# A change to a kernel

A Trainium2 kernel in raw Bass. Each change is traced through the code before it is run; then its result is given, and at the end why.

## The inputs

From the reference program:

~~~python
D_MODEL = 1024
BATCH = 1
SEQ = 256
DEPTH = 2
GRID_W = 64
CTX_LEN = 256
NORM_EPS = 1e-6
ROPE_THETA = 10000.0
Q_BLOCK = 128
GDN_HEADS = 8
GDN_DK = 64
GDN_DV = 64
GDN_CONV = 5
GDN_CHUNK = 64
GDN_QK_W = GDN_HEADS * GDN_DK
GDN_V_W = GDN_HEADS * GDN_DV
MLA_HEADS = 8
MLA_NOPE = 64
MLA_ROPE = 32
MLA_V = 64
MLA_Q_LORA = 256
MLA_KV_LORA = 128
NA_HEADS = 8
NA_DIM = 64
NA_WIN_H = 8
NA_WIN_W = 16
NA_W = NA_HEADS * NA_DIM
GQA_HEADS = 8
GQA_KV_HEADS = 2
GQA_DIM = 64
D_FF = -(-(8 * D_MODEL) // (3 * 256)) * 256
EVEN_SPLITS = (2 * GDN_QK_W + GDN_V_W, GDN_V_W, 2 * GDN_HEADS, 2 * GDN_HEADS, MLA_Q_LORA, MLA_KV_LORA, MLA_ROPE)
ODD_SPLITS = (NA_W, NA_W, NA_W, GQA_HEADS * GQA_DIM, GQA_KV_HEADS * GQA_DIM, GQA_KV_HEADS * GQA_DIM)
IN_EVEN = sum(EVEN_SPLITS)
IN_ODD = sum(ODD_SPLITS)
MIX_EVEN = GDN_V_W + MLA_HEADS * MLA_V
MIX_ODD = NA_W + GQA_HEADS * GQA_DIM
N_EVEN = (DEPTH + 1) // 2
N_ODD = DEPTH // 2
HEAD_DIM = 64
ATTN_WIDTH = D_MODEL // 2
KV_HEADS = 2
def setup_inputs(seed=0):
    out = dict(first_inputs(seed))
    for name, value in second_inputs(seed + 1).items():
        if name != "x":
            out[name + "_2"] = value
    return out
def setup_inputs(seed=0):
    import zlib
    import numpy as np
    out = dict(_drawn_inputs(seed))
    spreads = {}
    factors = {'mla_q_norm': 4.703,
     'mla_kv_norm': 2.98,
     'na_rpb': 12.351,
     'gqa_q_norm': 4.458,
     'gqa_k_norm': 4.477,
     'conv_ln_b_2': 4.665,
     'gdn_out_norm': 2.921}
    for name, (base, spread) in spreads.items():
        noise = np.random.default_rng([zlib.crc32(name.encode()), seed]).standard_normal(out[name].shape)
        drawn = base * np.exp(spread * noise) if base else spread * noise
        out[name] = jnp.asarray(drawn.astype(out[name].dtype))
    for name, factor in factors.items():
        out[name] = (out[name] * factor).astype(out[name].dtype)
    return out
~~~

## The kernel

This version passes the check below. Parts that the changes do not touch are left out, as marked.

~~~python
from contextlib import ExitStack
from dataclasses import dataclass
import concourse.bass as bass
from concourse import mybir
import numpy as np
F32 = mybir.dt.float32
I32 = mybir.dt.int32
ALU = mybir.AluOpType
ACT = mybir.ActivationFunctionType
AX = mybir.AxisListType.X
P = 128
D = 1024
KT = D // P
S = 256
T2 = 2 * S
# ... lines 16 to 21 left out
HEADS = 8
# ... lines 23 to 28 left out
def columns(width, start=0):
    return [list(range(start + P * i, start + P * (i + 1))) for i in range(width // P)]
EVEN_ODD = [0, 2, 4, 6, 1, 3, 5, 7]
# ... lines 32 to 34 left out
def paired(start):
    return [list(range(start + 64 * i, start + 64 * i + 64)) + list(range(start + 64 * (i + 4), start + 64 * (i + 4) + 64))
            for i in range(4)]
def pack_tiles(w, tiles, rows=None):
    rows = np.arange(w.shape[0]) if rows is None else rows
    out = []
    for t in tiles:
        t = np.array(t)
        b = np.zeros((len(rows), P), np.float32)
        b[:, t >= 0] = w[rows][:, t[t >= 0]]
        out.append(b.reshape(-1, P, P))
    return np.concatenate(out)
# ... lines 47 to 56 left out
def weight_blocks(x):
    out = []
    mods = [pack_rows(x["w_mod"][i], columns(2048, 2048 * n)) for i in range(2) for n in range(3)]
    out.append(mods[0])
    out.append(pack_tiles(x["w_in_even"][0], even_in_columns()))
    out += mods[1:5]
    kv = x["mla_w_kv_up"][0]
    out.append(pack_tiles(x["mla_w_q_up"][0], [list(range(96 * h, 96 * h + 96)) + [-1] * 32 for h in range(HEADS)]))
    out.append(pack_tiles(kv, [[128 * h + i for h in (2 * j, 2 * j + 1) for i in range(64)] for j in range(4)]))
    out.append(pack_tiles(kv, [[128 * h + 64 + i for h in (2 * j, 2 * j + 1) for i in range(64)] for j in range(4)]))
    out.append(pack_tiles(x["w_out_even"][0], columns(D)))
    out.append(np.zeros((-sum(len(a) for a in out) % CB, P, P), np.float32))
    out.append(mods[5])
# ... lines 70 to 79 stand in the diff
            out.append(pack_tiles(x["w_out_odd"][0], columns(D), rows))
        out.append((in_quarters, interleaved)[i](pack_tiles(x["w_ffn_gate"][i], columns(FF)), pack_tiles(x["w_ffn_up"][i], columns(FF)), KT))
        out.append(pack_tiles(x["w_ffn_down"][i], columns(D)))
    for i in range(2):
        w = x["w_in_2"][i]
        o = [0, 512, 640, 768, 1792, 1856, 1872, 2384]
        out.append(pack_tiles(w, columns(512, o[6])))
        out.append(pack_tiles(w, columns(256, o[7])))
        out.append(pack_rows(w, [list(range(o[5], o[5] + 16)) + [-1] * 112]))
        out.append(pack_tiles(w, [list(range(o[4], o[4] + 64)) * 2]))
# ... lines 90 to 98 left out
        rows = np.concatenate([np.array(t) for t in paired(0)] + [np.arange(512, 1024)])
# ... lines 100 to 170 left out
    at, out = 0, {}
# ... lines 172 to 199 left out
class Counter:
    def __init__(self, sem):
        self.sem, self.n = sem, 0
    def reserve(self, k):
        b = self.n
        self.n += k
        return b
def need(eng, deps):
    for sig, count in deps:
        if count > 0:
            eng.wait_ge(sig.sem, count)
class Plan:
    ENGINES = ("sync", "gpsimd", "scalar", "vector", "tensor")
    def __init__(self, nc, ctx, const_at, vector_at, n_blocks):
# ... lines 214 to 221 left out
        self.psum = ctx.enter_context(nc.psum_tensor("banks", [P, 8, 512], F32))
# ... lines 223 to 227 left out
    def sbuf(self, name, n, dt=F32):
        return self.ctx.enter_context(self.nc.sbuf_tensor(name, [P, n], dt))[:, :]
    def counter(self, name):
        if name not in self.counters:
            self.counters[name] = Counter(self.ctx.enter_context(self.nc.semaphore(name)))
        return self.counters[name]
    def c(self, name):
        at, n = self.const_at[name]
        return self.const[:, at:at + n]
    def v(self, name):
        at, n = self.vector_at[name]
        return self.vec[:, at:at + n]
    def bank(self, n, width=512):
        return self.psum[:, n, 0:width]
    def next_blocks(self, n, done):
        first = self.taken
        self.taken += n
        for c in range(first // CB, self.taken // CB + 1):
            self.last_use[c] = done
        return first
    def block(self, i, n=1):
        return self.ring[:, i // CB % RING, i % CB * P:(i % CB + n) * P]
    def arrived(self, pe, i):
        c = i // CB
        if c > self.seen_chunk:
            pe.wait_ge(self.chunk_arrived[c % RING].sem, 16 * (c // RING + 1))
            self.seen_chunk = c
    def add(self, **programs):
        self.programs.append(programs)
    def in_turn(self, eng, name):
        sig = self.steps[name]
        def step(ins):
            sig.n += 1
            ins.then_inc(sig.sem, 1)
            eng.wait_ge(sig.sem, sig.n)
            return ins
        return step
def matmul_stage(K, n_m, n_k, rhs, T, evac, deps, who=None, k_ready=None, rows=None, banks=(0, 1, 2, 3), squares=False):
    who = who or (lambda m: "scalar")
    made, out = K.counter("products"), {e: K.counter(f"taken_out_by_{e}") for e in ("scalar", "vector")}
    b = made.reserve(n_m)
    after = []
# ... lines 270 to 275 left out
    sb = added.reserve(n_m - 1) if squares else 0
# ... lines 277 to 310 left out
    K.add(tensor=tensor, scalar=taker("scalar"), vector=sum_squares if squares else taker("vector"))
# ... lines 312 to 317 left out
def token_stage(K, n_k, width, lhs, n_t, evac, deps, banks=(0, 1, 2, 3)):
    made, out = K.counter("products"), K.counter("taken_out_by_scalar")
# ... lines 320 to 322 left out
    def tensor(pe):
        need(pe, deps)
        for k in range(n_k):
            K.arrived(pe, first + k * n)
            for t in range(n_t):
                mm = pe.matmul(K.bank(banks[t], width), lhs(k, t), K.block(first + k * n, n)[:, 0:width], start=(k == 0), stop=(k == n_k - 1))
        mm.then_inc(made.sem, 1)
    def scalar(act):
        act.wait_ge(made.sem, b + 1)
        for t in range(n_t):
            evac(act, t, K.bank(banks[t], width)).then_inc(out.sem, 1)
    K.add(tensor=tensor, scalar=scalar)
    return [(out, e + n_t)]
def scale_stage(K, groups, T, lhs, scale, apply, deps, eps="eps", n_apply=None, src_ready=None, sums=None):
    squared, summed, rooted, applied = (K.counter(n) for n in ("squared", "summed", "rooted", "applied"))
    n = 1 if sums is not None else sum(len(g) for g in groups)
    sq, su, ro = squared.reserve(n if sums is None else 0), summed.reserve(n), rooted.reserve(len(groups))
# ... lines 340 to 368 left out
    def vector(dve):
        step = K.in_turn(dve, "vector")
        for g in range(len(groups)):
            dve.wait_ge(rooted.sem, ro + g + 1)
            r = K.inverse[:, g % 2, 0:T]
            step(dve.reciprocal(r, K.root[:, g % 2, 0:T]))
            apply(dve, g, r, lambda ins: ins.then_inc(applied.sem, 1))
    K.add(scalar=scalar, tensor=tensor, vector=vector)
    return applied, ap, [(applied, ap + (n_apply or len(groups)))]
def modulated_norm(K, h, T, lo, gain, shift, out, deps, src_ready=None):
    shifted = K.counter("shifted")
    b = shifted.reserve(KT)
    halves = range(lo // S, 2) if T == T2 or lo else range(2)
    def apply(dve, g, r, emit):
        for k in range(KT):
            for hf in halves:
                o = hf * S - lo
                ins = dve.scalar_tensor_tensor(out=out[:, k, o:o + S], in0=h[:, k, hf * S:hf * S + S], scalar=gain(k, hf), in1=r[:, o:o + S], op0=ALU.mult, op1=ALU.mult)
            emit(ins)
    applied, ap, ready = scale_stage(K, [[h[:, k, lo:lo + T] for k in range(KT)]], T, K.c("ones"), 1.0 / D, apply, deps, n_apply=KT, src_ready=src_ready)
    if shift is None:
        return (lambda k: [(applied, ap + k + 1)]), ready
    def scalar(act):
        for k in range(KT):
            act.wait_ge(applied.sem, ap + k + 1)
            for hf in halves:
                o = hf * S - lo
                ins = act.activation(out[:, k, o:o + S], out[:, k, o:o + S], ACT.Identity, bias=shift(k, hf))
            ins.then_inc(shifted.sem, 1)
    K.add(scalar=scalar)
    return (lambda k: [(shifted, b + k + 1)]), [(shifted, b + KT)]
def residual(K, h, T, lo, y, gain, deps):
    halves = range(lo // S, 2)
    def apply(dve, g, r, emit):
# ... lines 403 to 413 left out
    applied, ap, ready = scale_stage(K, [[y[:, k, 0:T] for k in range(KT)]], T, K.c("ones"), 1.0 / D, apply, deps, n_apply=KT, sums=K.sums[:, 0:T])
    return ready, lambda k: [(applied, ap + k + 1)]
class Modulation:
    def __init__(self, K, layer, n, silu, mod, product_bank, turned_bank, row=None):
        self.K, self.layer, self.n, self.silu, self.mod = K, layer, n, silu, mod
        self.banks = product_bank, turned_bank
        self.sig = [K.counter(x) for x in ("mod_product", "mod_kept", "mod_turned", "mod_added")]
        self.at = [x.reserve(1 if i else KT) for i, x in enumerate(self.sig)]
# ... lines 422 to 434 left out
    def keep(self, act):
# ... lines 436 to 438 left out
        act.activation(self.row, self.K.bank(self.banks[0]), ACT.Copy).then_inc(self.sig[1].sem, 1)
# ... lines 440 to 444 left out
    def add(self, dve):
        need(dve, self.after(2))
        bias = self.K.v("b_mod").rearrange("p (l n j m) -> p l n j m", l=2, n=3, j=4)[:, self.layer, self.n]
        two = self.K.bank(self.banks[1]).rearrange("p (m j c x) -> p j m c x", m=4, j=4, c=2)[:, :, :, :, 0]
        out = self.mod[:, self.layer, 16 * self.n:16 * self.n + 16, :].rearrange("p (j m) c -> p j m c", j=4)
        dve.tensor_tensor(out=out, in0=two, in1=bc(bias, 3, 2), op=ALU.add).then_inc(self.sig[3].sem, 1)
def first_norm(K, h, piece, gains, gain, shift, out, tokens_ready, rest_of_constants):
    counts = {"n_square": KT, "n_sum": 1, "n_root": 1, "n_inverse": 1, "n_unit": KT, "n_gains": 1, "n_by_scalar": KT // 2, "n_by_vector": KT // 2}
    sg = {n: K.counter(n) for n in counts}
    at = {n: sg[n].reserve(c) for n, c in counts.items()}
    r = K.inverse[:, 0, :]
    halves = lambda k: [(out[:, k, hf * S:hf * S + S], gain(k, hf), shift(k, hf)) for hf in range(2)]
    def tensor(pe):
        piece.product(pe, 0, 4)
        for k in range(KT):
            pe.wait_ge(sg["n_square"].sem, at["n_square"] + k + 1)
            mm = pe.matmul(K.bank(5), K.c("ones"), out[:, k, :], start=(k == 0), stop=(k == KT - 1))
        mm.then_inc(sg["n_sum"].sem, 1)
        piece.product(pe, 4, KT)
        piece.turn(pe)
    def scalar(act):
        need(act, tokens_ready)
        for k in range(KT):
            act.activation(out[:, k, :], h[:, k, :], ACT.Square).then_inc(sg["n_square"].sem, 1)
        act.wait_ge(sg["n_sum"].sem, at["n_sum"] + 1)
        act.activation(r, K.bank(5), ACT.Sqrt, bias=K.c("eps"), scale=1.0 / D).then_inc(sg["n_root"].sem, 1)
# ... lines 471 to 478 left out
    def vector(dve):
        dve.wait_ge(sg["n_root"].sem, at["n_root"] + 1)
        dve.reciprocal(r, r).then_inc(sg["n_inverse"].sem, 1)
# ... lines 482 to 486 left out
        gains(dve, K.in_turn(dve, "vector")).then_inc(sg["n_gains"].sem, 1)
# ... lines 488 to 493 left out
    K.add(tensor=tensor, scalar=scalar, vector=vector)
    return lambda k: [(sg[("n_by_vector", "n_by_scalar")[k % 2]], at[("n_by_vector", "n_by_scalar")[k % 2]] + k // 2 + 1)]
def gain_stage(K, deps, todo):
    sig = K.counter("gains")
    b = sig.reserve(1)
    def vector(dve):
        need(dve, deps)
        todo(dve, K.in_turn(dve, "vector")).then_inc(sig.sem, 1)
    K.add(vector=vector)
    return [(sig, b + 1)]
@dataclass
class Round:
    q: object
    k: object
    v: object
# ... lines 509 to 515 stand in the diff
    sg = {x: K.counter(x) for x in names}
    at = {x: sg[x].reserve(c) for x, c in names.items()}
    by = [i % 4 == 3 for i in range(n)]
    kept = [K.counter("turned_out_by_scalar"), K.counter("turned_out_by_vector")]
    kept_at = [kept[v].reserve(1) + 1 for v in by]
    prob, probT, small, spread = buf
    maximum, total, inverse = small[:, 0:4], small[:, 4:8], small[:, 8:12]
    def hit_kept(eng, i):
        eng.wait_ge(kept[by[i]].sem, kept_at[i])
    def take(eng, i):
        r, j = divmod(i, 2)
        nk = rounds[r].n // P
        eng.wait_ge(sg["turned"].sem, at["turned"] + i + 1)
        if r >= 2:
            eng.wait_ge(sg["weighed"].sem, at["weighed"] + r - 1)
        o, ps = probT[:, i % 4, 0:nk, :], K.bank(4 + j, rounds[r].n).rearrange("p (k n) -> p k n", k=nk)
        ins = eng.tensor_copy(o, ps) if by[i] else eng.activation(o, ps, ACT.Copy)
        ins.then_inc(kept[by[i]].sem, 1)
    def tensor(pe):
        need(pe, deps)
        def score(r):
            x = rounds[r]
            ps = [K.bank((2 * r + j) % 4, x.n) for j in range(2)]
# ... lines 539 to 545 left out
            for j in range(2 if x.bias else 0):
                b = x.bias(j)
                w = b.shape[-1]
                pe.matmul(ps[j][:, x.n - w:x.n], K.c(x.place), b, start=False, stop=True).then_inc(sg["scores"].sem, 1)
        def turn(r):
            for j in range(2):
# ... lines 552 to 557 left out
                mm.then_inc(sg["turned"].sem, 1)
# ... lines 559 to 566 left out
        def weigh(r):
# ... lines 568 to 571 left out
            nk = rounds[r].n // P
# ... lines 573 to 585 left out
    def scalar(act):
        def exponent(i):
            x = rounds[i // 2]
            act.wait_ge(sg["maxima"].sem, at["maxima"] + i + 1)
            if i >= 4:
                act.wait_ge(sg["turned"].sem, at["turned"] + i - 3)
            act.activation(prob[:, i % 4, 0:x.n], K.bank(i % 4, x.n), ACT.Exp, bias=maximum[:, i % 4:i % 4 + 1],
                           accum_out=total[:, i % 4:i % 4 + 1]).then_inc(sg["probabilities"].sem, 1)
        for r in range(len(rounds) + 1):
# ... lines 595 to 599 left out
            if r and r % 4 == 0:
# ... lines 601 to 604 left out
                act.activation(spread, K.bank(7), ACT.Copy).then_inc(sg["inverses_kept"].sem, 1)
    def vector(dve):
        for r in range(len(rounds) + 2):
            for i in range(2 * r, 2 * r + 2 if r < len(rounds) else 0):
                dve.wait_ge(sg["scores"].sem, at["scores"] + i + 1)
                dve.reduce_max(maximum[:, i % 4:i % 4 + 1], K.bank(i % 4, rounds[r].n), AX, negate=True).then_inc(sg["maxima"].sem, 1)
            for i in range(max(2 * r - 2, 0), 2 * min(r, len(rounds))):
                if by[i]:
                    take(dve, i)
            if r < len(rounds):
                dve.wait_ge(sg["probabilities"].sem, at["probabilities"] + 2 * r + 2)
                if r >= 2:
# ... lines 617 to 622 stand in the diff
                dve.wait_ge(sg["inverses_kept"].sem, at["inverses_kept"] + g + 1)
                o = outs[g]
                ps, iv = (a.rearrange("p (a n) -> p a n", a=o.shape[1]) for a in (K.bank(6), spread))
                dve.tensor_tensor(out=o, in0=ps, in1=iv, op=ALU.mult).then_inc(sg["group_out"].sem, 1)
    K.add(tensor=tensor, scalar=scalar, vector=vector)
    return [(sg["group_out"], at["group_out"] + len(outs))]
def rope_stage(K, items, rot, T, deps, tmp):
    turned, done = K.counter("rotated"), K.counter("roped")
    n = len(items)
    b, e = turned.reserve(n), done.reserve(n)
    def tensor(pe):
        need(pe, deps)
        for i, (x, lo, hi, *_) in enumerate(items):
            if i >= 2:
                pe.wait_ge(done.sem, e + i - 1)
            pe.matmul(K.psum[lo:hi, 4 + i % 2, 0:T], rot[lo:hi, lo:hi], x, start=True, stop=True).then_inc(turned.sem, 1)
    def vector(dve):
        step = K.in_turn(dve, "vector")
        need(dve, deps)
        for i, (x, lo, hi, cos, sin, out) in enumerate(items):
            dve.wait_ge(turned.sem, b + i + 1)
            dve.tensor_tensor(out=tmp[lo:hi, 0, 0:T], in0=K.psum[lo:hi, 4 + i % 2, 0:T], in1=sin, op=ALU.mult)
            step(dve.tensor_tensor(out=tmp[lo:hi, 1, 0:T], in0=x, in1=cos, op=ALU.mult))
            ins = dve.tensor_tensor(out=out, in0=tmp[lo:hi, 0, 0:T], in1=tmp[lo:hi, 1, 0:T], op=ALU.add)
            ins.then_inc(done.sem, 1)
            if i < n - 1:
                dve.wait_ge(done.sem, e + i + 1)
    K.add(tensor=tensor, vector=vector)
    return [(done, e + n)]
def feed_forward(K, u, T, n_f, hidden, tmp, y, deps, k_ready):
    made, gated, mixed = K.counter("pairs"), K.counter("gated"), K.counter("hidden")
# ... lines 654 to 657 left out
    def tensor(pe):
        need(pe, deps)
        for i in range(2 * n_f):
            if i >= 4:
                pe.wait_ge(mixed.sem, h + i // 2 - 1)
            for k in range(KT):
                if i == 0:
                    need(pe, k_ready(k))
                K.arrived(pe, first[i] + k)
                mm = pe.matmul(K.bank(i % 4, T), K.block(first[i] + k), u[:, k, 0:T], start=(k == 0), stop=(k == KT - 1))
            mm.then_inc(made.sem, 1)
    def scalar(act):
        for f in range(n_f):
            act.wait_ge(made.sem, b + 2 * f + 1)
            if f >= 2:
                act.wait_ge(mixed.sem, h + f - 1)
            act.activation(tmp[:, f % 2, 0:T], K.bank(2 * f % 4, T), ACT.Silu).then_inc(gated.sem, 1)
    def vector(dve):
        for f in range(n_f):
            dve.wait_ge(gated.sem, g + f + 1)
            dve.wait_ge(made.sem, b + 2 * f + 2)
            dve.tensor_tensor(out=hidden[:, f, 0:T], in0=K.bank((2 * f + 1) % 4, T), in1=tmp[:, f % 2, 0:T], op=ALU.mult).then_inc(mixed.sem, 1)
    K.add(tensor=tensor, scalar=scalar, vector=vector)
    return matmul_stage(K, KT, n_f, lambda k: hidden[:, k, 0:T], T,
                        lambda e, m, ps: e.activation(y[:, m, 0:T], ps, ACT.Copy), [],
                        k_ready=lambda k: [(mixed, h + k + 1)], banks=(4, 5, 6, 7), squares=True)
class WideFeedForward:
    H = KT // 2
    def __init__(self, K, u, n_f, hidden, token_sums, sums, quarters, first_out):
        self.K, self.u, self.n = K, u, n_f
        self.hidden, self.t, self.s, self.z, self.p1 = hidden, token_sums, sums, quarters, first_out
        counts = {"f_weights": n_f, "f_tokens": 4, "f_products": n_f, "f_first": n_f, "f_quarters": n_f, "f_gate": n_f // 2, "f_hidden": n_f // 2}
        self.sg = {c: K.counter(c) for c in counts}
        self.at = {c: self.sg[c].reserve(x) for c, x in counts.items()}
# ... lines 692 to 697 left out
    def outs(self, p):
# ... lines 699 to 701 left out
        K, sg, at = self.K, self.sg, self.at
# ... lines 703 to 706 left out
        step = K.in_turn(dve, "vector")
# ... lines 708 to 710 left out
        step(dve.tensor_tensor(out=s1, in0=a21, in1=a22, op=ALU.add))
        step(dve.tensor_tensor(out=s2, in0=s1, in1=a11, op=ALU.subtract))
        dve.tensor_tensor(out=s4, in0=a12, in1=s2, op=ALU.subtract).then_inc(sg["f_weights"].sem, 1)
    def run(self, deps, k_ready, second_half, meanwhile):
        K, sg, at, H, u, n = self.K, self.sg, self.at, self.H, self.u, self.n
# ... lines 716 to 756 left out
        def scalar(act):
            for p in range(n):
                act.wait_ge(sg["f_products"].sem, at["f_products"] + p + 1)
                if p:
                    act.wait_ge(sg["f_quarters"].sem, at["f_quarters"] + p)
                act.activation(self.p1, self.outs(p)[1], ACT.Copy).then_inc(sg["f_first"].sem, 1)
                if p % 2 == 0:
                    act.wait_ge(sg["f_quarters"].sem, at["f_quarters"] + p + 1)
                    act.activation(self.hidden[:, p:p + 2, :].rearrange("p f n -> p (f n)"), z[:, 0:4].rearrange("p i n -> p (i n)"), ACT.Silu).then_inc(sg["f_gate"].sem, 1)
# ... lines 766 to 793 left out
        K.add(tensor=tensor, scalar=scalar, vector=vector)
        ready = lambda k: [(sg["f_hidden"], at["f_hidden"] + k // 2 + 1)]
# ... lines 796 to 810 left out
def bc(ap, axis, n):
    ap = ap.unsqueeze(axis)
    return ap.to_broadcast([n if i == axis else s for i, s in enumerate(ap.shape)])
# ... lines 814 to 818 left out
    sg = {n: K.counter(n) for n in per}
    at = {n: sg[n].reserve(c * NP) for n, c in per.items()}
# ... lines 821 to 824 left out
    qT, kT, ktok, vtok, O = B["qT"], B["kT"], B["ktok"], B["vtok"], B["O"]
    order = ((0, 1), (1, 0))
    halves = (slice(0, 64), slice(64, 128))
# ... lines 828 to 1055 left out
        step = K.in_turn(dve, "vector")
# ... lines 1057 to 1136 left out
    K.add(tensor=tensor, scalar=scalar, vector=vector, gpsimd=gpsimd)
    return [(sg[n], at[n] + per[n] * NP) for n in ("g_o_out", "g_uw_out")] + fills[-1].after(3)
def even_projections(K, R, u, k_ready, qkvT, gate, qd, kvd, kpe, ktok, vtok, pads, conv, narrow, low_squares):
# ... lines 1140 to 1143 left out
    NF = 19
    counts = {"e_gates": 1, "e_product": NF, "e_taken": NF, "e_cleared": 1, "e_conv": 12, "e_silu": 12, "e_square": 8, "e_sum": 8, "e_root": 8,
              "e_unit": 8, "e_turned": 8, "e_turn_out": 8, "e_narrow": 1, "e_spread": 1, "e_key": 1, "e_shifted": 1, "e_soft": 1, "e_decay": 1,
              "e_cumsum": 1, "e_diff": 1, "e_factors": 1, "e_last": 1, "e_rows": 1, "e_small": 2, "e_low_square": 2, "e_low_sum": 2, "e_low_root": 2, "e_low": 2}
    sg = {n: K.counter(n) for n in counts}
    at = {n: sg[n].reserve(c) for n, c in counts.items()}
# ... lines 1150 to 1152 left out
    sums = K.bank(7, 256)
    roots = [K.root[:, 0], K.root[:, 1], K.inverse[:, 0], K.inverse[:, 1]]
# ... lines 1155 to 1197 left out
            pe.matmul(sum_bank(i), K.c("halves"), K.square[:, i % 2], start=True, stop=True).then_inc(sg["e_sum"].sem, 1)
# ... lines 1199 to 1235 left out
    def scalar(act):
        def take(f):
            act.wait_ge(sg["e_product"].sem, at["e_product"] + f + 1)
            ps = K.bank(f % 4)
# ... lines 1240 to 1248 left out
        def root(i):
# ... lines 1250 to 1252 left out
            act.activation(roots[i % 4], sum_bank(i), ACT.Sqrt, bias=K.c("eps")).then_inc(sg["e_root"].sem, 1)
# ... lines 1254 to 1263 left out
        act.activation(lg, lg, ACT.Exp, scale=-1.0).then_inc(sg["e_small"].sem, 1)
        take(0)
        act.wait_ge(sg["e_small"].sem, at["e_small"] + 2)
        act.activation(lg, lg, ACT.Ln, bias=1.0).then_inc(sg["e_soft"].sem, 1)
        for f in range(NF - 1):
            if f:
                take(f)
            if 1 <= f <= 12:
# ... lines 1272 to 1274 left out
                if m < 8:
# ... lines 1276 to 1278 left out
                    act.activation(K.square[:, m % 2], qkvT[:, m, :], ACT.Square).then_inc(sg["e_square"].sem, 1)
            if f == 2:
                act.wait_ge(sg["e_spread"].sem, at["e_spread"] + 1)
                act.activation(kpe[64:96, :], K.psum[64:96, 6, :], ACT.Copy).then_inc(sg["e_key"].sem, 1)
            elif f == 4:
# ... lines 1284 to 1287 left out
                act.activation(gl_raw.rearrange("p j t h -> p (j t h)"), sums[:, 128:256], ACT.Exp).then_inc(sg["e_factors"].sem, 1)
# ... lines 1289 to 1291 left out
            elif f == 14:
                act.wait_ge(sg["e_sum"].sem, at["e_sum"] + 8)
                act.wait_ge(sg["e_taken"].sem, at["e_taken"] + 15)
                act.activation(K.square, qd, ACT.Square).then_inc(sg["e_low_square"].sem, 1)
                act.activation(low_squares, kvd[:, 0, :], ACT.Square).then_inc(sg["e_low_square"].sem, 1)
                turn_out(0)
                turn_out(1)
            elif f == 15:
# ... lines 1300 to 1302 left out
                for i in range(2):
                    act.wait_ge(sg["e_low_sum"].sem, at["e_low_sum"] + i + 1)
                    act.activation(roots[i], K.bank(4 + i), ACT.Sqrt, bias=K.c("eps"), scale=1.0 / (256, 128)[i]).then_inc(sg["e_low_root"].sem, 1)
# ... lines 1306 to 1308 left out
    def vector(dve):
        step = K.in_turn(dve, "vector")
# ... lines 1311 to 1330 left out
        def low_rank(i):
            dve.wait_ge(sg["e_low_root"].sem, at["e_low_root"] + i + 1)
            step(dve.reciprocal(roots[i], roots[i]))
            tiles, gain = ([qd[:, 0, :], qd[:, 1, :]], K.v("mla_q_norm")) if i == 0 else ([kvd[:, 0, :]], K.v("mla_kv_norm"))
# ... lines 1335 to 1340 left out
        dve.tensor_tensor(out=x[:, :, 0:16], in0=ab[:, :, 0:16], in1=bc(R.rows[:, 16:32], 1, 4), op=ALU.add).then_inc(sg["e_shifted"].sem, 1)
# ... lines 1342 to 1344 left out
        step(dve.scalar_tensor_tensor(out=soft, in0=x, scalar=0.0, in1=lg, op0=ALU.max, op1=ALU.add))
        dve.scalar_tensor_tensor(out=g, in0=soft[:, :, 0:16], scalar=-1.0, in1=bc(ea, 1, 4), op0=ALU.mult, op1=ALU.mult).then_inc(sg["e_decay"].sem, 1)
# ... lines 1347 to 1350 left out
        step(dve.tensor_tensor(out=diff, in0=sums[:, 64:128].rearrange("p (t d h) -> p d t h", t=4, d=2), in1=gc, op=ALU.subtract))
# ... lines 1352 to 1364 left out
    def gpsimd(pool):
        for a in pads:
            ins = pool.memset(a, 0.0)
        ins.then_inc(sg["e_cleared"].sem, 1)
    K.add(tensor=tensor, scalar=scalar, vector=vector, gpsimd=gpsimd)
    def last_product(pe):
        pe.wait_ge(sg["e_taken"].sem, at["e_taken"] + NF - 4)
        for k in range(KT):
            K.arrived(pe, first[NF - 1] + k)
            mm = pe.matmul(K.bank((NF - 1) % 4), K.block(first[NF - 1] + k), u[:, k, :], start=(k == 0), stop=(k == KT - 1))
        mm.then_inc(sg["e_product"].sem, 1)
    def last_taken(act):
        act.wait_ge(sg["e_product"].sem, at["e_product"] + NF)
        act.activation(gate[:, NF - 16, :], K.bank((NF - 1) % 4), ACT.Silu).then_inc(sg["e_taken"].sem, 1)
    last = {"product": last_product, "take": last_taken, "taken": [(sg["e_taken"], at["e_taken"] + NF)], "others_taken": [(sg["e_taken"], at["e_taken"] + NF - 1)]}
    ready = [(sg[n], at[n] + counts[n]) for n in ("e_last", "e_factors", "e_key", "e_unit", "e_turn_out")]
# ... lines 1381 to 1387 stand in the diff
        for i in range(4):
            pe.wait_ge(squared.sem, sq + i + 1)
            pe.matmul(K.bank(4 + i), K.c("halves"), squares[i], start=True, stop=True).then_inc(summed.sem, 1)
    def scalar(act):
        need(act, deps)
        for i in range(4):
            act.activation(squares[i], O[:, i, :], ACT.Square).then_inc(squared.sem, 1)
# ... lines 1395 to 1409 stand in the diff
    qkvT, gate = area.get(12, T), area.get(4, T)
    qd, kvd, kpe = area.get(2, T), area.get(1, T), area.get(T)
    conv_area = Area(R.arena[:, 10240:])
    pads = [conv_area.get(2, S + 4) for _ in range(2)]
    conv = [conv_area.get(2, S) for _ in range(2)]
    G = R.gate
    ya = Area(R.y)
    B = {"ktok": ya.get(4, 512), "vtok": ya.get(4, 512)}
    projected, low_ready, last_gate = even_projections(K, R, u, k_ready, qkvT, gate, qd, kvd, kpe, B["ktok"], B["vtok"], pads, conv,
                                                       R.extra[:, 0:P].rearrange("p (t n) -> p t n", t=4), R.extra[:, 512:1024])
# ... lines 1420 to 1436 left out
    z = zero.reserve(1)
    def clear_states(pool):
        need(pool, projected)
        for d in range(2):
            ins = pool.memset(B["states"][d][0], 0.0)
        ins.then_inc(zero.sem, 1)
    K.add(gpsimd=clear_states)
    ready = projected + [(zero, z + 1)]
    pairs = (((0, 0), (1, 1)), ((0, 1), (1, 0)), ((0, 2), (1, 3)), ((0, 3), (1, 2)))
# ... lines 1446 to 1472 stand in the diff
            for t in range(2):
# ... lines 1474 to 1483 stand in the diff
    nv, gv = area.get(4, 512), area.get(4, P)
# ... lines 1485 to 1507 stand in the diff
                    v=lambda j, kt, i=i: nv[:, kt, 64 * (2 * i + j):64 * (2 * i + j) + 64], n=T2,
                    bias=lambda j, i=i, t=t: table[:, 2 * i + j, t, :], place="mirror") for i in range(4) for t in range(2)]
    rounds += [Round(q=lambda j, i=i, t=t: gq[part(j), i, t * P:t * P + P], k=lambda j: gk[part(j), 0, :],
                     v=lambda j, kt: gv[:, kt, 64 * j:64 * j + 64], n=T2) for i in range(4) for t in range(2)]
    return attention_stage(K, rounds, [R.mixed[:, i:i + 2, :] for i in (0, 2, 4, 6)], r + table_ready, buf)
def bias_load(K, R, rpb, deps):
    loaded = K.counter("bias_loaded")
    lb = loaded.reserve(16 * 4 * HEADS)
    def gpsimd(pool):
        need(pool, deps)
        for r in range(4):
            for h in range(HEADS):
                src = bass.AP(rpb.tensor, rpb.offset + (h * 15 + 7 - r) * 31 + 15 - 63, [[1, 64], [31, 4], [1, 64]])
                pool.dma_start(R.table[64 * (r % 2):64 * (r % 2) + 64, h, r // 2, :].rearrange("p (a b) -> p a b", a=4), src).then_inc(loaded.sem, 16)
    K.add(gpsimd=gpsimd)
    return [(loaded, lb + 16 * 4 * HEADS)]
def bias_window(K, R, deps):
    done = K.counter("bias_ready")
    db = done.reserve(1)
    def vector(dve):
        need(dve, deps)
        step = K.in_turn(dve, "vector")
        flat = R.table.rearrange("p h t (r c) -> p (h t r) c", c=64)
        step(dve.scalar_tensor_tensor(out=flat, in0=flat, scalar=1.0, in1=bc(K.c("window"), 1, 64), op0=ALU.mult, op1=ALU.mult))
        dve.tensor_tensor(out=flat, in0=flat, in1=bc(K.c("outside"), 1, 64), op=ALU.add).then_inc(done.sem, 1)
    K.add(vector=vector)
    return [(done, db + 1)]
def position_tables(K, R, deps):
    a, b = K.counter("angles"), K.counter("sines")
    ab, sb = a.reserve(1), b.reserve(1)
    ang, turns, quarter = R.angle, R.turns, R.quarter
# ... lines 1539 to 1542 left out
    def vector(dve):
        need(dve, deps)
        step = K.in_turn(dve, "vector")
        step(dve.tensor_copy(ang, R.positions))
        step(dve.tensor_scalar(ang, ang, K.c("dsa_freq"), None, ALU.mult))
        step(dve.tensor_scalar(turns, ang, 1.0 / two_pi, 12582912.0, ALU.mult, ALU.add))
        step(dve.tensor_scalar(turns, turns, 12582912.0, None, ALU.subtract))
        for part in (c1, c2, c3):
            step(dve.scalar_tensor_tensor(out=ang, in0=turns, scalar=-part, in1=ang, op0=ALU.mult, op1=ALU.add))
        dve.tensor_scalar(ang, ang, 3.1415925, -3.1415925, ALU.min, ALU.max).then_inc(a.sem, 1)
    def scalar(act):
        act.wait_ge(a.sem, ab + 1)
        K.in_turn(act, "scalar")(act.activation(quarter, ang, ACT.Abs))
        act.activation(R.dsa_sin, ang, ACT.Sin)
        act.activation(R.dsa_cos, quarter, ACT.Sin, bias=K.c("half_pi"), scale=-1.0).then_inc(b.sem, 1)
    K.add(vector=vector, scalar=scalar)
    return [(b, sb + 1)]
def sparse_mixer(K, R, layer, u, deps, k_ready):
    area = Area(R.arena, R.y)
    q, kk, qi, ki = area.get(4, S), area.get(1, S), area.get(8, S), area.get(1, S)
# ... lines 1563 to 1565 left out
    values, wi = area.get(2, P), area.get(2, 16)
    buf = attention_buffers(K, area)
    tmp = area.get(2, 2, S)
# ... lines 1569 to 1572 left out
    sums = [area.get(2, 16 + S) for _ in range(4)]
    z = area.get(2, S)
    mix = R.mix2
    cos, sin = R.dsa_cos, R.dsa_sin
# ... lines 1577 to 1582 left out
    turns = [[ki[:, 0, :]]] + [[qi[:, i, :], qi[:, i + 1, :]] for i in (0, 2, 4, 6)] + [[q[:, i, :], q[:, i + 1, :]] for i in (0, 2)] + [[kk[:, 0, :]]]
# ... lines 1584 to 1586 left out
    counts = {"in_product": len(tiles), "in_taken": len(tiles), "in_cleared": 1, "in_rotated": 8, "in_roped": 8, "in_dots": 8, "in_relu": 8,
              "in_added": 8, "in_conv": 1, "in_pool": 1, "in_mean": 1, "in_centred": 1, "in_squared": 1, "in_variance": 1, "in_root": 1,
              "in_normed": 1, "in_active": 1, "in_small": 1, "in_small_out": 1, "in_masks": 1}
    sg = {n: K.counter(n) for n in counts}
    at = {n: sg[n].reserve(c) for n, c in counts.items()}
# ... lines 1592 to 1595 left out
    def tensor(pe):
        need(pe, deps)
        def project(m):
            name, _ = tiles[m]
# ... lines 1600 to 1614 left out
        def rotate(j):
            pe.wait_ge(sg["in_taken"].sem, at["in_taken"] + needs[j])
            for i, x in enumerate(turns[j]):
                mm = pe.matmul(K.bank(turn_bank[j])[:, i * S:i * S + S], K.c("rot_dsa"), x, start=True, stop=True)
            mm.then_inc(sg["in_rotated"].sem, 1)
# ... lines 1620 to 1639 left out
        def small():
# ... lines 1641 to 1743 left out
        step = K.in_turn(dve, "vector")
# ... lines 1745 to 1836 left out
    K.add(tensor=tensor, scalar=scalar, vector=vector, gpsimd=clear)
    ready = [(sg[n], at[n] + counts[n]) for n in ("in_masks", "in_roped", "in_taken", "in_small_out")]
    part = lambda j: slice(64 * j, 64 * j + 64)
    rounds = [Round(q=lambda j, i=i, t=t: q[part(j), i, t * P:t * P + P], k=lambda j, t=t: kk[part(j), 0, 0:P * (t + 1)],
                    v=lambda j, kt: values[:, kt, 64 * j:64 * j + 64], n=P * (t + 1),
                    bias=lambda j, t=t: mask[:, t, 0:P * (t + 1)]) for t in range(2) for i in range(4)]
# ... lines 1843 to 1847 left out
        K = Plan(nc, ctx, const_at, vector_at, n_blocks)
# ... lines 1849 to 1853 left out
        K.n_square = 2
        K.square = K.sbuf("squares", 2 * T2).rearrange("p (i n) -> p i n", i=2)
        K.root = K.sbuf("roots", 2 * T2).rearrange("p (i n) -> p i n", i=2)
# ... lines 1857 to 2066 left out
~~~

## The check

Each version is built for the chip and then run in the instruction-level simulator with its race detector on. The run must end, and the outputs must be finite and agree with the reference within bounds. A version can fail by a data race, a semaphore race, a deadlock, NaN or inf, wrong values, a read of memory that it has not written, or a refusal by the build. The simulator fills memory that was never written with NaN and refuses most reads of bytes that still belong to an earlier tile.

## Change 1, to the kernel above

~~~diff
--- before.py
+++ after.py
@@ -70,10 +70,10 @@
     for i in range(2):
         if i == 1:
             w = x["w_in_odd"][0]
+            out.append(pack_tiles(w, paired(1536)))
+            out.append(pack_tiles(w, columns(128, 2048)))
             out.append(pack_tiles(w, columns(512)))
-            out.append(pack_tiles(w, paired(1536)))
             out.append(pack_tiles(w, columns(512, 512)))
-            out.append(pack_tiles(w, columns(128, 2048)))
             out.append(pack_rows(w, columns(512, 1024)))
             out.append(pack_rows(w, columns(128, 2176)))
             rows = np.concatenate([np.arange(512)] + [np.array(t) for t in paired(512)])
@@ -509,7 +509,7 @@
     n: int
     bias: object = None
     place: str = "ident"
-def attention_stage(K, rounds, outs, deps, buf):
+def attention_stage(K, rounds, outs, deps, buf, beside=None):
     n = 2 * len(rounds)
     names = {"scores": n, "maxima": n, "probabilities": n, "turned": n, "row_inverses": len(rounds), "spread_inverses": len(rounds),
              "weighed": len(rounds), "inverses_kept": len(outs), "group_out": len(outs)}
@@ -617,6 +617,8 @@
                     dve.wait_ge(sg["spread_inverses"].sem, at["spread_inverses"] + r - 1)
                 s = 2 * r % 4
                 dve.reciprocal(inverse[:, s:s + 2], total[:, s:s + 2]).then_inc(sg["row_inverses"].sem, 1)
+                if beside:
+                    beside(dve, r)
             if r >= 5 and (r - 2) % 4 == 3:
                 g = (r - 2) // 4
                 dve.wait_ge(sg["weighed"].sem, at["weighed"] + 4 * g + 4)
@@ -1381,7 +1383,8 @@
     return ready, [(sg["e_low"], at["e_low"] + 2)], last
 def output_norm(K, O, gate, deps):
     squared, summed, rooted, done = (K.counter(n) for n in ("o_square", "o_sum", "o_root", "o_gated"))
-    sq, su, ro, dn = (c.reserve(4) for c in (squared, summed, rooted, done))
+    sq, su, ro = (c.reserve(4) for c in (squared, summed, rooted))
+    dn = done.reserve(16)
     squares = [K.square[:, 0], K.square[:, 1], K.inverse[:, 0], K.inverse[:, 1]]
     roots = [K.root[:, 0], K.root[:, 1], K.square[:, 0], K.square[:, 1]]
     def tensor(pe):
@@ -1395,15 +1398,15 @@
         for i in range(4):
             act.wait_ge(summed.sem, su + i + 1)
             act.activation(roots[i], K.bank(4 + i), ACT.Sqrt, bias=K.c("eps"), scale=1.0 / 64).then_inc(rooted.sem, 1)
-    def vector(dve):
+    def beside(dve, r):
         step = K.in_turn(dve, "vector")
-        for i in range(4):
-            dve.wait_ge(rooted.sem, ro + i + 1)
-            step(dve.reciprocal(roots[i], roots[i]))
-            step(dve.scalar_tensor_tensor(out=O[:, i, :], in0=O[:, i, :], scalar=K.v("gdn_out_norm"), in1=roots[i], op0=ALU.mult, op1=ALU.mult))
-            dve.tensor_tensor(out=O[:, i, :], in0=O[:, i, :], in1=gate[:, i, :], op=ALU.mult).then_inc(done.sem, 1)
-    K.add(tensor=tensor, scalar=scalar, vector=vector)
-    return [(done, dn + 4)], [(rooted, ro + 4)]
+        i, c = r // 4, slice(r % 4 * P, r % 4 * P + P)
+        dve.wait_ge(rooted.sem, ro + i + 1)
+        step(dve.reciprocal(roots[i][:, c], roots[i][:, c]))
+        step(dve.scalar_tensor_tensor(out=O[:, i, c], in0=O[:, i, c], scalar=K.v("gdn_out_norm"), in1=roots[i][:, c], op0=ALU.mult, op1=ALU.mult))
+        dve.tensor_tensor(out=O[:, i, c], in0=O[:, i, c], in1=gate[:, i, c], op=ALU.mult).then_inc(done.sem, 1)
+    K.add(tensor=tensor, scalar=scalar)
+    return [(done, dn + 16)], [(rooted, ro + 4)], beside
 def even_mixer(K, R, u, k_ready, mod_pieces):
     T = T2
     area = Area(R.arena)
@@ -1446,27 +1449,14 @@
     ready = delta_stage(K, B, G, pairs, [mod_pieces.pop(0)(6, 7) for _ in pairs], last_gate, ready)
     assert not mod_pieces
     O = B["O"]
-    gdn_ready, rooted = output_norm(K, O, gate, ready)
+    gdn_ready, rooted, normalise = output_norm(K, O, gate, ready)
     ma = Area(R.u, R.y, R.arena)
     q, k = ma.get(8, T), ma.get(8, T)
     ma = Area(R.arena[:, 10240:], R.arena[:, 0:8192])
     values = ma.get(4, 512)
     buf = attention_buffers(K, ma)
-    tmp = ma.get(2, T)
-    mq = matmul_stage(K, HEADS, 2, lambda kk: qd[:, kk, :], T, lambda e, m, ps: e.activation(q[0:96, m, :], ps, ACT.Copy, scale=96 ** -0.5), ready + low_ready, rows=lambda m: (0, 96))
-    def nope(e, m, ps):
-        e.activation(k[0:64, 2 * m, :], ps[0:64, :], ACT.Copy)
-        return e.activation(k[0:64, 2 * m + 1, :], ps[64:128, :], ACT.Copy)
-    mk = matmul_stage(K, 4, 1, lambda kk: kvd[:, 0, :], T, nope, mq)
-    mv = token_stage(K, 1, 512, lambda kk, t: kvd[:, 0, t * P:t * P + P], 4, lambda e, t, ps: e.activation(values[:, t], ps, ACT.Copy), mk)
-    lat = slice(S, T2)
-    items = [(q[0:96, h, lat], 0, 96, K.c("mla_cos")[0:96], K.c("mla_sin")[0:96], q[0:96, h, lat]) for h in range(HEADS)]
-    items.append((kpe[64:96, lat], 64, 96, K.c("mla_cos")[64:96], K.c("mla_sin")[64:96], kpe[64:96, lat]))
-    rr = rope_stage(K, items, K.c("rot_mla"), S, mv + rooted, tmp)
-    spread, sb = K.counter("rotary_key_spread"), None
-    sb = spread.reserve(1)
-    K.add(vector=lambda dve: (need(dve, rr), dve.tensor_copy(k[64:96], bc(kpe[64:96, :], 1, 8)).then_inc(spread.sem, 1)))
-    ready = rr + [(spread, sb + 1)] + mv + mk
+    tmp = ma.get(2, 2, S)
+    ready = latent_up(K, qd, kvd, kpe, q, k, values, tmp, ready + low_ready, rooted)
     rounds, outs = [], []
     for c0, n in ((S, T2), (0, S)):
         for i in range(4):
@@ -1474,10 +1464,135 @@
                 rounds.append(Round(q=lambda j, i=i, c=c0 + t * P: q[0:96, 2 * i + j, c:c + P], k=lambda j, i=i, n=n: k[0:96, 2 * i + j, 0:n],
                                     v=lambda j, kt, i=i: values[:, kt, 64 * (2 * i + j):64 * (2 * i + j) + 64], n=n))
         outs += [R.mix[:, 4 + i:6 + i, c0:c0 + S] for i in (0, 2)]
-    ready = attention_stage(K, rounds, outs, ready, buf)
+    ready = attention_stage(K, rounds, outs, ready, buf, normalise)
     return ready + gdn_ready
+def latent_up(K, qd, kvd, kpe, q, k, values, tmp, deps, banks_free):
+    counts = {"l_products": 13, "l_taken": 16, "l_key_turned": 1, "l_key": 1, "l_turned": 4, "l_roped": 4}
+    sg = {n: K.counter(n) for n in counts}
+    at = {n: sg[n].reserve(c) for n, c in counts.items()}
+    spread = K.counter("l_key_spread")
+    sp = spread.reserve(16)
+    q_first = [K.next_blocks(2, (sg["l_products"], at["l_products"] + h + 1)) for h in range(HEADS)]
+    k_first = [K.next_blocks(1, (sg["l_products"], at["l_products"] + HEADS + m + 1)) for m in range(4)]
+    v_first = K.next_blocks(4, (sg["l_products"], at["l_products"] + 13))
+    lat = slice(S, T2)
+    def tensor(pe):
+        need(pe, deps)
+        def rotate(i):
+            pe.wait_ge(sg["l_taken"].sem, at["l_taken"] + 2 * i + 2)
+            if i >= 2:
+                pe.wait_ge(sg["l_roped"].sem, at["l_roped"] + i - 1)
+            for j in range(2):
+                mm = pe.matmul(K.psum[0:96, 5 + i % 2, j * S:j * S + S], K.c("rot_mla")[0:96, 0:96], q[0:96, 2 * i + j, lat], start=True, stop=True)
+            mm.then_inc(sg["l_turned"].sem, 1)
+        for h in range(HEADS):
+            if h >= 4:
+                pe.wait_ge(sg["l_taken"].sem, at["l_taken"] + h - 3)
+            for kk in range(2):
+                K.arrived(pe, q_first[h] + kk)
+                mm = pe.matmul(K.psum[0:96, h % 4, :], K.block(q_first[h] + kk)[:, 0:96], qd[:, kk, :], start=(kk == 0), stop=(kk == 1))
+            mm.then_inc(sg["l_products"].sem, 1)
+            if h == 2:
+                need(pe, banks_free)
+                pe.matmul(K.psum[64:96, 4, 0:S], K.c("rot_mla")[64:96, 64:96], kpe[64:96, lat], start=True, stop=True).then_inc(sg["l_key_turned"].sem, 1)
+            if h % 2 and h > 1:
+                rotate(h // 2 - 1)
+        for m in range(4):
+            pe.wait_ge(sg["l_taken"].sem, at["l_taken"] + 5 + m)
+            K.arrived(pe, k_first[m])
+            pe.matmul(K.bank(m), K.block(k_first[m]), kvd[:, 0, :], start=True, stop=True).then_inc(sg["l_products"].sem, 1)
+        rotate(3)
+        K.arrived(pe, v_first)
+        for t in range(4):
+            pe.wait_ge(sg["l_taken"].sem, at["l_taken"] + 9 + t)
+            mm = pe.matmul(K.bank(t), kvd[:, 0, t * P:t * P + P], K.block(v_first, 4), start=True, stop=True)
+        mm.then_inc(sg["l_products"].sem, 1)
+    def scalar(act):
+        for h in range(HEADS):
+            act.wait_ge(sg["l_products"].sem, at["l_products"] + h + 1)
+            act.activation(q[0:96, h, :], K.psum[0:96, h % 4, :], ACT.Copy, scale=96 ** -0.5).then_inc(sg["l_taken"].sem, 1)
+        for m in range(4):
+            act.wait_ge(sg["l_products"].sem, at["l_products"] + HEADS + m + 1)
+            act.activation(k[0:64, 2 * m, :], K.bank(m)[0:64], ACT.Copy)
+            act.activation(k[0:64, 2 * m + 1, :], K.bank(m)[64:128], ACT.Copy).then_inc(sg["l_taken"].sem, 1)
+        act.wait_ge(sg["l_products"].sem, at["l_products"] + 13)
+        for t in range(4):
+            act.activation(values[:, t], K.bank(t), ACT.Copy).then_inc(sg["l_taken"].sem, 1)
+    def vector(dve):
+        step = K.in_turn(dve, "vector")
+        need(dve, deps)
+        dve.wait_ge(sg["l_key_turned"].sem, at["l_key_turned"] + 1)
+        x, a, b = kpe[64:96, lat], tmp[64:96, 0, 0], tmp[64:96, 1, 0]
+        dve.tensor_tensor(out=a, in0=K.psum[64:96, 4, 0:S], in1=K.c("mla_sin")[64:96], op=ALU.mult)
+        step(dve.tensor_tensor(out=b, in0=x, in1=K.c("mla_cos")[64:96], op=ALU.mult))
+        dve.tensor_tensor(out=x, in0=a, in1=b, op=ALU.add).then_inc(sg["l_key"].sem, 1)
+        dve.wait_ge(sg["l_key"].sem, at["l_key"] + 1)
+        for i in range(4):
+            dve.wait_ge(sg["l_turned"].sem, at["l_turned"] + i + 1)
+            x, a, b = q[0:96, 2 * i:2 * i + 2, lat], tmp[0:96, 0], tmp[0:96, 1]
+            turned = K.psum[0:96, 5 + i % 2, :].rearrange("p (j n) -> p j n", j=2)
+            dve.tensor_tensor(out=a, in0=turned, in1=bc(K.c("mla_sin")[0:96], 1, 2), op=ALU.mult)
+            step(dve.tensor_tensor(out=b, in0=x, in1=bc(K.c("mla_cos")[0:96], 1, 2), op=ALU.mult))
+            dve.tensor_tensor(out=x, in0=a, in1=b, op=ALU.add).then_inc(sg["l_roped"].sem, 1)
+            if i < 3:
+                dve.wait_ge(sg["l_roped"].sem, at["l_roped"] + i + 1)
+    def gpsimd(pool):
+        pool.wait_ge(sg["l_key"].sem, at["l_key"] + 1)
+        pool.dma_start(k[64:96], bc(kpe[64:96, :], 1, HEADS)).then_inc(spread.sem, 16)
+    K.add(tensor=tensor, scalar=scalar, vector=vector, gpsimd=gpsimd)
+    return [(sg["l_taken"], at["l_taken"] + 16), (sg["l_roped"], at["l_roped"] + 4), (spread, sp + 16)]
 def attention_buffers(K, area):
     return area.get(4, 512), area.get(4, 4, P), K.small, area.get(512)
+def head_squares(K, gq, gk, deps):
+    made = K.counter("h_squares")
+    b = made.reserve(2)
+    def scalar(act):
+        need(act, deps)
+        act.activation(K.square.rearrange("p i n -> p (i n)"), gq.rearrange("p i n -> p (i n)"), ACT.Square).then_inc(made.sem, 1)
+        act.activation(K.inverse[:, 1], gk[:, 0], ACT.Square).then_inc(made.sem, 1)
+    K.add(scalar=scalar)
+    return [(made, b + 2)]
+def head_norms(K, gq, gk, scaled_gain, tmp, squares_made):
+    counts = {"h_sums": 1, "h_roots": 1, "h_normed": 2, "h_turned": 1, "h_roped": 1}
+    sg = {n: K.counter(n) for n in counts}
+    at = {n: sg[n].reserve(c) for n, c in counts.items()}
+    lat = slice(S, T2)
+    cos, sin = K.c("gqa_cos"), K.c("gqa_sin")
+    flat = K.root.rearrange("p i n -> p (i n)")
+    def sums(pe):
+        need(pe, squares_made)
+        for i in range(2):
+            pe.matmul(K.bank(4 + i), K.c("halves"), K.square[:, i], start=True, stop=True)
+        pe.matmul(K.bank(6), K.c("halves"), K.inverse[:, 1], start=True, stop=True).then_inc(sg["h_sums"].sem, 1)
+    def scalar(act):
+        act.wait_ge(sg["h_sums"].sem, at["h_sums"] + 1)
+        act.activation(flat, K.psum[:, 4:6, :].rearrange("p i n -> p (i n)"), ACT.Sqrt, bias=K.c("eps"), scale=1.0 / 64)
+        act.activation(K.inverse[:, 0], K.bank(6), ACT.Sqrt, bias=K.c("eps"), scale=1.0 / 64).then_inc(sg["h_roots"].sem, 1)
+    def turns(pe):
+        pe.wait_ge(sg["h_normed"].sem, at["h_normed"] + 2)
+        for i in range(2):
+            pe.matmul(K.bank(4 + i), K.c("rot_gqa"), gq[:, 2 * i:2 * i + 2, :], start=True, stop=True)
+        pe.matmul(K.bank(6, S), K.c("rot_gqa"), gk[:, 0, lat], start=True, stop=True).then_inc(sg["h_turned"].sem, 1)
+    def vector(dve):
+        step = K.in_turn(dve, "vector")
+        step(dve.tensor_scalar(scaled_gain, K.v("gqa_q_norm"), 0.125, None, ALU.mult))
+        dve.wait_ge(sg["h_roots"].sem, at["h_roots"] + 1)
+        x = gq.rearrange("p i n -> p (i n)")
+        step(dve.reciprocal(flat, flat))
+        dve.scalar_tensor_tensor(out=x, in0=x, scalar=scaled_gain, in1=flat, op0=ALU.mult, op1=ALU.mult).then_inc(sg["h_normed"].sem, 1)
+        step(dve.reciprocal(K.inverse[:, 0], K.inverse[:, 0]))
+        dve.scalar_tensor_tensor(out=gk[:, 0], in0=gk[:, 0], scalar=K.v("gqa_k_norm"), in1=K.inverse[:, 0], op0=ALU.mult, op1=ALU.mult).then_inc(sg["h_normed"].sem, 1)
+        dve.wait_ge(sg["h_turned"].sem, at["h_turned"] + 1)
+        for i in range(2):
+            x, a, b = gq[:, 2 * i:2 * i + 2, :], tmp[:, 0].rearrange("p (j n) -> p j n", j=2), tmp[:, 1].rearrange("p (j n) -> p j n", j=2)
+            dve.tensor_tensor(out=a, in0=K.bank(4 + i).rearrange("p (j n) -> p j n", j=2), in1=bc(sin, 1, 2), op=ALU.mult)
+            step(dve.tensor_tensor(out=b, in0=x, in1=bc(cos, 1, 2), op=ALU.mult))
+            step(dve.tensor_tensor(out=x, in0=a, in1=b, op=ALU.add))
+        dve.tensor_tensor(out=tmp[:, 0, 0:S], in0=K.bank(6, S), in1=sin, op=ALU.mult)
+        step(dve.tensor_tensor(out=tmp[:, 1, 0:S], in0=gk[:, 0, lat], in1=cos, op=ALU.mult))
+        dve.tensor_tensor(out=gk[:, 0, lat], in0=tmp[:, 0, 0:S], in1=tmp[:, 1, 0:S], op=ALU.add).then_inc(sg["h_roped"].sem, 1)
+    K.add(tensor=sums, scalar=scalar, vector=vector)
+    return turns, [(sg["h_roped"], at["h_roped"] + 1)]
 def odd_mixer(K, R, u, deps, k_ready, table_ready):
     area = Area(R.arena, R.y)
     nq, gq, nk, gk = area.get(4, S), area.get(4, S), area.get(4, T2), area.get(1, T2)
@@ -1485,23 +1600,17 @@
     buf = attention_buffers(K, area)
     tmp = area.get(2, T2)
     lat = slice(S, T2)
-    r = matmul_stage(K, 8, KT, lambda k: u[:, k, lat], S,
-                     lambda e, m, ps: e.activation(nq[:, m, :], ps, ACT.Copy, scale=0.125) if m < 4 else e.activation(gq[:, m - 4, :], ps, ACT.Copy), deps, k_ready=k_ready)
-    r = matmul_stage(K, 5, KT, lambda k: u[:, k, :], T2,
-                     lambda e, m, ps: e.activation(nk[:, m, :] if m < 4 else gk[:, 0, :], ps, ACT.Copy), r)
+    r = matmul_stage(K, 4, KT, lambda k: u[:, k, lat], S, lambda e, m, ps: e.activation(gq[:, m, :], ps, ACT.Copy), deps, k_ready=k_ready)
+    r = matmul_stage(K, 1, KT, lambda k: u[:, k, :], T2, lambda e, m, ps: e.activation(gk[:, 0, :], ps, ACT.Copy), r)
+    squares_made = head_squares(K, gq, gk, r)
+    r = matmul_stage(K, 4, KT, lambda k: u[:, k, lat], S, lambda e, m, ps: e.activation(nq[:, m, :], ps, ACT.Copy, scale=0.125), [])
+    scaled_gain = K.small[:, 12:13]
+    turns, roped = head_norms(K, gq, gk, scaled_gain, tmp, squares_made)
+    r = matmul_stage(K, 4, KT, lambda k: u[:, k, :], T2, lambda e, m, ps: e.activation(nk[:, m, :], ps, ACT.Copy), r)
+    K.add(tensor=turns)
     tokens = lambda k, t: u[:, k, t * P:t * P + P]
     r = token_stage(K, KT, 512, tokens, 4, lambda e, t, ps: e.activation(nv[:, t], ps, ACT.Copy), r)
-    r = token_stage(K, KT, P, tokens, 4, lambda e, t, ps: e.activation(gv[:, t], ps, ACT.Copy), r)
-    scaled_gain = K.small[:, 12:13]
-    K.add(vector=lambda dve: K.in_turn(dve, "vector")(dve.tensor_scalar(scaled_gain, K.v("gqa_q_norm"), 0.125, None, ALU.mult)))
-    def head_norm(x, gain):
-        def apply(dve, g, rs, emit):
-            emit(dve.scalar_tensor_tensor(out=x(g), in0=x(g), scalar=gain, in1=rs, op0=ALU.mult, op1=ALU.mult))
-        return apply
-    _, _, r = scale_stage(K, [[gq[:, g, :]] for g in range(4)], S, K.c("halves"), 1.0 / 64, head_norm(lambda g: gq[:, g, :], scaled_gain), r)
-    _, _, r = scale_stage(K, [[gk[:, 0, :]]], T2, K.c("halves"), 1.0 / 64, head_norm(lambda g: gk[:, 0, :], K.v("gqa_k_norm")), r)
-    items = [(x, 0, P, K.c("gqa_cos"), K.c("gqa_sin"), x) for x in [gq[:, g, :] for g in range(4)] + [gk[:, 0, lat]]]
-    r = rope_stage(K, items, K.c("rot_gqa"), S, r, tmp)
+    r = token_stage(K, KT, P, tokens, 4, lambda e, t, ps: e.activation(gv[:, t], ps, ACT.Copy), r) + roped
     table = R.table
     part = lambda j: slice(64 * j, 64 * j + 64)
     rounds = [Round(q=lambda j, i=i, t=t: nq[part(j), i, t * P:t * P + P], k=lambda j, i=i: nk[part(j), i, :],
~~~

### Trace

1. The hunks, in order.
   - `weight_blocks`: the odd layer's blocks become gq (4 tiles), gk (1), nq (4), nk (4), then the unchanged value blocks.
   - `attention_stage`: gains `beside`, called on the vector queue once per round.
   - `output_norm`: loses its vector program. The same work becomes `beside(dve, r)` on 128-column pieces, and `o_gated` is reserved 16.
   - `even_mixer`: the latent stages give way to `latent_up`; `tmp` becomes `get(2, 2, S)`.
   - `latent_up`: banks 0–3 for products, 4 for the key, 5 and 6 for rotations, six `l_*` counters, and a Pool DMA on `l_key_spread`.
   - `head_squares`, `head_norms`: `K.square`, `K.inverse`, `K.root`, banks 4–6, five `h_*` counters plus `h_squares`.
   - `odd_mixer`: gq, gk, squares, nq with deps `[]`, norms, nk, turns, nv, gv.

2. Weight order. The consumers in `odd_mixer` take `matmul_stage(K, 4, ...)` into gq, 1 into gk, 4 into nq, 4 into nk, then nv and gv. That is the packed order. In `latent_up`, `next_blocks` takes 8×2, then 4×1, then 4, matching `mla_w_q_up` (256 rows, 8 tiles) and the two `kv` packs. `K.arrived` is called in ascending order. This closes.

3. Does `beside` get the right pieces? The rounds are 2 token ranges × 4 `i` × 2 `t` = 16, so r = 0..15. r = 0 gives i = 0, columns 0:128; r = 6 gives i = 1, columns 256:384; r = 15 gives i = 3, columns 384:512. The 16 `done` increments equal `done.reserve(16)`. The last product in each piece follows a `step`, so its input is complete.

4. Are roots, O and gate intact that late? Roots are `K.root` and `K.square`; neither `latent_up` nor the printed attention lines write them. Gate lies at arena 6144:8192 (after `qkvT`, 12×512). The new buffers ask for 2048 + 2048 + 2048 + 512 + 1024 = 7680 elements from `R.arena[:,10240:]`, then `[0:8192]`. The first range already held pads and conv of 2064, so `values` fits there and at most 5632 falls at the start of the second, below 6144 under sequential allocation. `Area` itself and the place of O are left out; `tmp` has the same size as before. No overlap appears. Each piece waits `rooted`, whose scalar instructions follow the Square reads of O and their `need(act, deps)`.

5. `latent_up` products. h = 0..3 fill banks 0..3. h = 4 waits `l_taken` 1 and reuses bank 0; h = 7 waits 4. Key product m waits 5+m, which is the evacuation of q(4+m) from bank m. Value product t waits 9+t, the evacuation of key product t. Products total 8+4+1 = 13 and evacuations 8+4+4 = 16, as reserved.

6. `latent_up` rotations. After h = 3, `rotate(0)` waits `l_taken` 2; after h = 5, `rotate(1)` waits 4; after h = 7, `rotate(2)` waits 6 and `l_roped` 1 before reusing bank 5; `rotate(3)` waits 8 and `l_roped` 2 before bank 6. Two start=True products share a bank on disjoint columns. The Trainium skill's PSUM page says the flag clears bits and not data, and neither half accumulates afterwards, so both survive. Bank 4 and the rotation banks were last read by `output_norm`'s Sqrt; `need(pe, banks_free)` at h = 2 precedes all of them.

7. Cycle in `latent_up`? Vector waits deps, then `l_key_turned` and `l_turned` 1, both issued by PE before it first waits on `l_roped`. Scalar only needs products in order. No cycle. `tmp` reuse is guarded by the waits on `l_key` and `l_roped`.

8. The Pool DMA. `k[64:96]` is [32, 8, 512], and the source `bc(kpe[64:96, :], 1, HEADS)` is the same shape with a repeated source dimension. A source may repeat. It waits `l_key`, which follows vector's `need(dve, deps)`, so the old tenants of `R.y` are released. Its 16 increments are awaited through `(spread, sp + 16)`. Partitions 64:96 are disjoint from the scalar writes at 0:64. Sound.

9. `head_norms` data. The squares wait on r (gq and gk taken). gq has 4×256 = 1024 columns, the size of flat `K.square`. PE sums wait `h_squares` 2. The Sqrt reads banks 4:6 and 6; vector waits `h_roots`; `turns` waits `h_normed` 2 and only then overwrites banks 4–6. The roping loop steps before reusing `tmp`, and attention waits `roped`. The queue order on PE is nq, sums, nk, turns, nv; on scalar it is squares, nq, roots, nk. No wait points forward in a circle.

10. The seams between product stages in `odd_mixer`. Formerly each stage was passed the previous `r`. Now gq gets `deps`, gk gets `r`, nk gets `r`, nv gets `r`, but nq reads:
   `r = matmul_stage(K, 4, KT, lambda k: u[:, k, lat], S, ..., [])`
   No `banks=` is given to gk or nq, so both use the default `banks=(0, 1, 2, 3)`. Question: what keeps nq's first product off the bank that still holds gk?

11. Tracing it. gk has one product, m = 0, in bank 0 if the bank follows m. PE runs 8 matmuls and increments `products`. Scalar then begins `e.activation(gk[:, 0, :], ps, ACT.Copy)`, reading 512 columns of bank 0. PE's next program is nq, since `head_squares` adds only `scalar`. With deps `[]` and no `k_ready`, nq m = 0 waits at most for its weight chunk, a ring signal unrelated to scalar's copy. It writes bank 0, all quadrants, with a start flag.

12. Could an unseen wait close this? The body of `matmul_stage` is left out. The visible stages order bank reuse inside a stage by counts (`if i >= 4` in `feed_forward`, `h >= 4` here), and the printed `token_stage` has only `need(pe, deps)` for its first bank use. The other printed call with `[]`, in `feed_forward`, moves to `banks=(4, 5, 6, 7)`, away from the preceding products in 0–3. If the body rotates banks by the running product count, gk and nq m = 0 would differ, but nothing printed shows that. The squares' `need(act, deps)` holds scalar, not PE.

13. The consequence. The Trainium skill's PSUM page says a TensorE write and a ScalarE read on the same bank and quadrant at once collide, with no arbitration. The two accesses have no semaphore chain between them: gk's `taken_out_by_scalar` is not waited on by PE until nk. With a race detector on, the missing order is enough.

14. Remaining operands. `turns` passes a [128, 2, 256] moving operand into a 512-column bank: equal counts, fp32, one bank. Vector's two-input operations pair SBUF inputs with matching start partitions (64 with 64, 0 with 0) and take at most one PSUM tensor.

15. Weighing. The even half and the deferred normalisation close on printed waits. The one open place is nq's empty deps over bank 0, while scalar may still copy gk out. Unless the omitted body orders or rotates banks across stages, the forecast is a PSUM data race there, before any wrong value is compared.

Verdict before the run: it fails with a data race (chance of passing: 32 in 100).

### Result

The version failed with a data race.

~~~text
PsumBankConflict: PSUM bank conflict (core 0): Activation READ(banks) and the earlier PE WRITE(banks) both use PSUM bank 0, partitions 0-31, and nothing orders them: the earlier instruction is PE instruction #4564 and engine Activation is only synchronized with PE instructions through #4563.
Prior Instruction I-11023 :  PE Matmult out=[dt.float32@banks_set:[[4096, 128], [1, 256]]] in=[dt.float32@normed_set+256:[[4096, 128], [1, 256]], dt.float32@weight_ring_set+9216:[[10240, 128], [1, 128]]] start_tensor_calc=True stop_tensor_calc=False tile_size=(128, 128) tile_position=(0, 0) 
Current Instruction I-1589 : ACT Activation wait:S[products]>=21 out=[dt.float32@arena_set+4096:[[14916, 128], [1, 512]]] in=[dt.float32@banks_set:[[4096, 128], [1, 512]], 0, 1, 0] func=ActivationFunctionType.Copy  update:S[taken_out_by_scalar]++1
~~~

## Trying a fix

Steps 10 to 13 found this. The ACT copy into `arena_set+4096` is gk's, held by `products` 21; PE #4564, 256 columns from `normed_set+256`, is nq's first product, past #4563. PE needs gk's `taken_out_by_scalar` count, which `r` already carries.

~~~diff
--- before.py
+++ after.py
@@ -1604,5 +1604,5 @@
     r = matmul_stage(K, 1, KT, lambda k: u[:, k, :], T2, lambda e, m, ps: e.activation(gk[:, 0, :], ps, ACT.Copy), r)
     squares_made = head_squares(K, gq, gk, r)
-    r = matmul_stage(K, 4, KT, lambda k: u[:, k, lat], S, lambda e, m, ps: e.activation(nq[:, m, :], ps, ACT.Copy, scale=0.125), [])
+    r = matmul_stage(K, 4, KT, lambda k: u[:, k, lat], S, lambda e, m, ps: e.activation(nq[:, m, :], ps, ACT.Copy, scale=0.125), r)
     scaled_gain = K.small[:, 12:13]
     turns, roped = head_norms(K, gq, gk, scaled_gain, tmp, squares_made)
~~~

PE now waits for gk's copy before nq overwrites bank 0. That copy precedes the squares in the scalar queue and waits only for gk's product, so no cycle arises. The counts stay unchanged, and every other seam in `odd_mixer` already waits for the preceding copies. What remains is a second fault in `head_norms`, in the odd attention or in left-out lines, none of which the failing run had reached. Its printed waits close, so a pass is likely. Chance of passing: 85 in 100.

The patched version passed the check.

The run bears out the missing wait, and the patched version was not run on a chip. The patch cures the fault. It gives up the overlap of nq's first products with gk's copy and leaves the squares beside nq. That `r` carries gk's `taken_out_by_scalar` count is likely, since the return of `matmul_stage` is left out. The forecast's "none of which the failing run had reached" is not shown: the `scaled_gain` line in `head_norms` has no wait.

## Why change 1 failed

The checker's rule, as the message gives it, is that two engines on the same bank and partitions need an order between them. Before the change the 5-tile stage's `r` went into the next stage, so PE waited for those copies.

The overlap could do harm on a chip too: the PSUM page of the Trainium skill says a TensorE write meeting a ScalarE read in one bank and quadrant is not arbitrated, raises `PSUM_COLLISION` and mostly gives wrong reads.

The trace in hindsight. The forecast was right, and for the right cause: steps 10 and 11 decided it.

Step 10 overstates "Formerly each stage was passed the previous `r`": the first call was passed `deps, k_ready=k_ready`; only the later ones took `r`.

Steps 11 and 12 rested on the left-out `matmul_stage` body. The failing run settles both doubts: gk and nq's first product use bank 0, and no hidden wait orders them. Step 4 rested on the left-out `Area` class and the unseen place of O. Its sums recount: 2048 + 2048 + 2048 + 512 + 1024 = 7680, less 2048 is 5632. The trace named no second fault, and the patched version showed none.

To carry over. When a product stage's dependency list is emptied or stages are reordered, check which PSUM banks the earlier stages on PE used and whether PE waits for the copies out of them. Where the operands are already waited for, an empty list is safe from this bank conflict if another wait orders those copies first, or if the new products go to banks, or to quadrants of a bank, that no pending copy still reads.
